# A change to a kernel

A Trainium2 kernel in raw Bass. Each change is traced through the code before it is run; then its result is given, and at the end why.

## The inputs

From the reference program:

~~~python
D_MODEL = 1024
BATCH = 1
SEQ = 512
DEPTH = 1
GRID_W = 64
CTX_LEN = 256
HEAD_DIM = 64
ATTN_HEADS = 8
ATTN_KV_HEADS = 2
GQA_GROUP = ATTN_HEADS // ATTN_KV_HEADS
RET_HEADS = 8
ATTN_WIDTH = ATTN_HEADS * HEAD_DIM
KV_WIDTH = ATTN_KV_HEADS * HEAD_DIM
RET_WIDTH = RET_HEADS * HEAD_DIM
MIX_WIDTH = ATTN_WIDTH + RET_WIDTH
IN_PROJ_WIDTH = ATTN_WIDTH + 2 * KV_WIDTH + 4 * RET_WIDTH
SPLITS = (ATTN_WIDTH, ATTN_WIDTH + KV_WIDTH, ATTN_WIDTH + 2 * KV_WIDTH,
          ATTN_WIDTH + 2 * KV_WIDTH + RET_WIDTH, ATTN_WIDTH + 2 * KV_WIDTH + 2 * RET_WIDTH,
          ATTN_WIDTH + 2 * KV_WIDTH + 3 * RET_WIDTH)
FFN_HIDDEN = -(-8 * D_MODEL // (3 * 256)) * 256
N_MOD = 6
QBLOCK = 128
RET_CHUNK = 128
ROPE_BASE = 10000.0
ATTN_SCALE = HEAD_DIM ** -0.5
EPS = 1e-6
N_MIXERS = 2
N_HY_LAYERS = (DEPTH + N_MIXERS - 1) // N_MIXERS
N_ML_LAYERS = DEPTH // N_MIXERS
SHORT_W = 3
HY_EMB_BANDS = 16
HY_EMB_DIM = 1 + 2 * HY_EMB_BANDS
HY_FILTER_WIDTH = 64
ML_HEADS = 4
def setup_inputs(seed=0):
    out = dict(first_inputs(seed))
    for name, value in second_inputs(seed + 1).items():
        if name != "x":
            out[name + "_2"] = value
    return out
def setup_inputs(seed=0):
    import zlib
    import numpy as np
    out = dict(_drawn_inputs(seed))
    spreads = {}
    factors = {'g_post_mix': 3.685,
     'g_pre_ffn': 2.929,
     'g_post_ffn': 3.753,
     'q_norm_g': 8.0,
     'k_norm_g': 8.0,
     'mod_b_2': 3.708,
     'norm_g_2': 8.0,
     'final_g_2': 19.845,
     'hy_b_in_2': 8.0,
     'hy_sc_b_2': 8.0,
     'hy_f_b1_2': 8.0,
     'hy_f_b2_2': 8.0,
     'hy_f_b3_2': 7.363,
     'hy_freq_2': 8.0,
     'hy_b_out_2': 200.0,
     'ffn_conv_b_2': 58.98}
    for name, (base, spread) in spreads.items():
        noise = np.random.default_rng([zlib.crc32(name.encode()), seed]).standard_normal(out[name].shape)
        drawn = base * np.exp(spread * noise) if base else spread * noise
        out[name] = jnp.asarray(drawn.astype(out[name].dtype))
    for name, factor in factors.items():
        out[name] = (out[name] * factor).astype(out[name].dtype)
    return out
~~~

## The kernel

This version passes the check below. Parts that the changes do not touch are left out, as marked.

~~~python
from contextlib import ExitStack
import numpy as np
import concourse.bass as bass
from concourse import mybir
F32 = mybir.dt.float32
F32R = mybir.dt.float32r
ALU = mybir.AluOpType
ACT = mybir.ActivationFunctionType
P = 128
D = 1024
KT = D // P
L = 512
LC = 256
LA = L + LC
HD = 64
# ... lines 16 to 21 left out
MODU = NCHUNK * KT
GRID_W = 64
ROWS = L // GRID_W
HYF = 64
BANDS = 16
EPS = 1e-6
# ... lines 28 to 39 left out
COL = {}
# ... lines 41 to 47 left out
DER = {}
# ... lines 49 to 52 left out
U1 = KT * P
# ... lines 54 to 58 left out
MRING = 3
MOD_ORDER = (8, 0, 9, 1, 10, 2, 11, 12, 3, 13, 14, 4, 15, 5, 6, 7)
MOD_ON_PE = 6
MOD_ROWS = (8, 9, 10, 11, 12, 13, 14, 15, 6, 7)
# ... lines 63 to 65 left out
RAW = 4
START, ORD, NUNIT, WIDTH = {}, {}, {}, {}
# ... lines 68 to 76 left out
        self.eng, self.sem, self.n, self.i, self.per = eng, sem, 0, None, 0
# ... lines 78 to 89 left out
def build(nc, xT, ctxT, cols, mats, w, rope, rdist, crow, mod_x, mod_w, mod_c, posT, fw, fwout, decay, fwd4, inv, out):
    def sb(name, at, shape, dt=F32):
        return nc.alloc_sbuf_tensor_at(name, shape, dt, offset=BASE + at)
    with ExitStack() as stack:
        BASE = (nc.sbuf_base + 63) // 64 * 64
        K = 1024
# ... lines 96 to 102 left out
        ones = sb("ones", o_mat, [P, P])
# ... lines 104 to 107 left out
        X = sb("X", o_x, [P, KT, L])
# ... lines 109 to 114 left out
        H = sb("H", o_h, [P, 2, KT, L], F32R)
        Y = sb("Y", o_h, [P, KT, L])
        o_r = o_h + 32 * K
        assert BASE + o_r + 102 * K <= nc.sbuf_usable_end, (BASE + o_r + 102 * K, nc.sbuf_usable_end)
        sqb = sb("sqb", o_t, [P, 2, L])
        rstd = sb("rstd", o_t + 4 * K, [P, L])
        rstdc = sb("rstdc", o_t + 16 * K, [P, LC])
        accc = sb("accc", o_t + 17 * K, [P, LC])
        tb = sb("tb", o_t + 6 * K, [P, 4, L])
        acc = sb("acc", o_t + 14 * K, [P, L])
        rtmp = sb("rtmp", o_t + 18 * K, [P, L])
# ... lines 126 to 166 left out
        mfirst = [sb(f"mfirst{i}", o_h + 4 * K * i, [P, U1]) for i in range(8)] + \
                 [sb(f"mfirst{i}", o_r + 24 * K + 4 * K * (i - 8), [P, U1]) for i in range(8, 12)]
        mring = [sb("mring0", o_t + 8 * K, [P, D]), sb("mring1", o_t + 16 * K, [P, D]), sb("mring2", o_r + 96 * K, [P, D])]
# ... lines 170 to 175 stand in the diff
        cva = sb("cva", o_t + 14 * K, [P, 2, ROWS, GRID_W])
        invt = sb("invt", o_r + 8 * K, [P, 4, 2, 256])
        dect = sb("dect", o_h + 16 * K, [P, 2, 4, 512])
# ... lines 179 to 202 left out
        PS = stack.enter_context(nc.psum_tensor("PS", [P, 8, 512], F32))
        def col(name, i=0, n=1):
            return colt[:, COL[name] + i:COL[name] + i + n]
        def der(name, i=0, n=1):
            return dert[:, DER[name] + i:DER[name] + i + n]
        def sem(name):
            return stack.enter_context(nc.semaphore(name))
# ... lines 210 to 221 left out
        s_out = sem("s_out")
        wload = [sem(f"wload{i}") for i in range(RAW)]
        w_hi = sem("w_hi")
# ... lines 225 to 235 stand in the diff
        s_pool = sem("s_pool")
        silu_c = sem("silu_c")
        f_mm, f_arg, f_sin = sem("f_mm"), sem("f_arg"), sem("f_sin")
        n_sq, n_acc, n_ss, n_rt = sem("n_sq"), sem("n_acc"), sem("n_ss"), sem("n_rt")
        n_rs, n_hi, n_h, n_x = sem("n_rs"), sem("n_hi"), sem("n_h"), sem("n_x")
        n_t = sem("n_t")
        n_fin = sem("n_fin")
        n_y = sem("n_y")
# ... lines 244 to 266 left out
        y_b, y_c, y_z, z_tr, z_n, z_f, z_e, z_b, z_y = (
            sem("y_b"), sem("y_c"), sem("y_z"), sem("z_tr"), sem("z_n"), sem("z_f"), sem("z_e"), sem("z_b"),
# ... lines 269 to 276 stand in the diff
        block = stack.enter_context(nc.Block())
        NCTX = 10
# ... lines 279 to 306 left out
        def shifted(tap):
            dy, dx = tap // 3 - 1, tap % 3 - 1
# ... lines 309 to 316 stand in the diff
            return len([j for j in range(k + 1) if j not in PE_SUMS])
        NH = {0: 0, 1: KT, 3: 2 * KT, 5: 3 * KT, 6: 4 * KT}
        NX = {2: 0, 4: KT}
        def last_tile(eng, k):
            eng.wait_ge(n_x if k in NX else n_h, (NX[k] if k in NX else NH[k]) + KT)
        def root_of(k):
            return rstdc[:, :] if k == 1 else rstd[:, :]
        def wait_tile(eng, k, kt):
# ... lines 325 to 339 left out
        def q_high(t, e):
            return H[:, 0, 2 + e, :] if t % 2 == 0 else QS1[:, 0, e, :]
        def q_low(t, e):
            return H[:, 1, 2 + e, :] if t % 2 == 0 else QS1[:, 1, e, :]
        def p_tile(v):
            return PA[:, v % 12, :] if v % 12 < 6 else PB[:, v % 12 - 6, :]
        def out_bank(t):
            return PS[:, 6 + t % 2, :]
        MOD_LEAD = 4
        def ffn_mods(y):
            first = 5 * (y // 4) + (0, 2, 3, 4)[y % 4]
            return [k for k in range(first, first + (2 if y % 4 == 0 else 1)) if k < MOD_C]
# ... lines 352 to 358 stand in the diff
                sp.dma_start(wraw[:, dst_slot, 0:WIDTH[name]], src).then_inc(wload[dst_slot], 16)
            def load_static(name, i):
                g = START[name] + i
                if g >= RAW:
                    split, ordinal = KIND[g - RAW]
                    if split:
                        sp.wait_ge(w_lo, ordinal + 1)
# ... lines 366 to 374 left out
            def load_loop(name, first, times):
                with sp.Fori(0, times) as i:
                    for u in range(RAW):
                        sp.wait_ge(w_lo, i * RAW + (ORD[name] + first + u - RAW + 1))
                        load(name, i, (START[name] + first + u) % RAW, w[name][i * RAW + (first + u)])
            sp.dma_start(colt[:, :], cols).then_inc(s_cols, 16)
            for v in range(2):
                sp.dma_start(crow_t[:, v, :], crow[:, 2 * v]).then_inc(s_crow, 16)
            def load_first(x):
# ... lines 384 to 390 stand in the diff
            for k0 in (0, KT // 2):
                sp.dma_start(X[:, k0:k0 + KT // 2, :], xT[:, k0:k0 + KT // 2]).then_inc(s_x, 16)
            for x in range(6, 13):
                load_first(x)
            sp.dma_start(Xc[:, :, :], ctxT).then_inc(s_xc, 16)
            for x in range(13, 16):
                load_first(x)
            for j, m in ((1, bones), (2, swap), (3, ident)):
                sp.dma_start(m[:, :], mats[j]).then_inc(s_small, 16)
# ... lines 400 to 406 stand in the diff
                    load_beside(i - 2)
                elif 7 <= i < 5 + MOD_W:
                    load_beside(i - 5)
                if i == 1:
                    sp.dma_start(posb[:, :], posT).then_inc(s_feat, 16)
                    sp.dma_start(fwb[:, :, :], fw).then_inc(s_feat, 16)
                if i == 2:
                    sp.dma_start(ropet[:, :, :], rope).then_inc(s_rope, 16)
                if i == 6:
                    sp.wait_ge(n_h, 2 * KT)
                    sp.dma_start(rd[:, :, :], rdist).then_inc(s_rd, 16)
            for i in range(MOD_B - MOD_W):
                load_static("mod_b", i)
            sp.wait_ge(r_q, NPAIR)
            sp.dma_start(crow_t[:, 1, :], crow[:, 1]).then_inc(s_crow, 16)
            for i in range(8):
# ... lines 423 to 429 stand in the diff
                else:
                    load_static("ffn_out", x - 2 * FT)
                    if x == 2 * FT + 7:
                        sp.wait_ge(w_done, ORD["ffn_out"])
                        sp.dma_start(dect[:, 0, :, :], decay[0]).then_inc(s_dec[0], 16)
                    elif x == 2 * FT + 9:
                        sp.wait_ge(m_rd, MOD_B + MOD_C)
                        sp.dma_start(fwo[0:HYF, :, :], fwout[0]).then_inc(s_hyc, 16)
# ... lines 438 to 454 left out
            load_loop("up", 0, 2 * FT // RAW)
            load_loop("down", 0, 4)
            for a, b in ((0, 3), (3, 5), (5, 7), (7, 8)):
                sp.wait_ge(n_fin, b)
                sp.dma_start(out[:, a:b], Y[:, a:b, :]).then_inc(s_out, 16)
            sp.wait_ge(s_out, 64)
# ... lines 461 to 469 stand in the diff
            o, g, n = ORD[name] + i, START[name] + i, WIDTH[name]
            k = 0 if r is None else r
# ... lines 472 to 478 stand in the diff
            o, g, n = ORD[name] + i, START[name] + i, WIDTH[name]
            k = 0 if r is None else r
            dve.wait_ge(w_hi, k * RAW + (o + 1))
            part_hi, part_lo = split_parts(name, i, r)
            nc.vector.tensor_tensor(part_lo, wraw[:, g % RAW, 0:n], part_hi.bitcast(F32), ALU.subtract).then_inc(w_lo, 1)
        def split_matmuls(pe, o, psum, h, kts, wk0, first, last, ready=None):
# ... lines 485 to 494 left out
        def pair_matmuls(pe, o, psums, h, ready, lag):
            for step in range(KT + lag):
                for u, kt in ((0, step), (1, step - lag)):
                    if not 0 <= kt < KT:
                        continue
                    if u == 0:
                        pe.wait_ge(ready[0], ready[1] + kt + 1)
                    for a, b in ((0, 0), (0, 1), (1, 0)):
                        mm = nc.tensor.matmul(psums[u], wsp[:, (o + u) % 2, a, kt * P:(kt + 1) * P], h[:, b, kt, :],
                                              start=kt == 0 and (a, b) == (0, 0),
                                              stop=kt == KT - 1 and (a, b) == (1, 0))
                    if kt == KT - 1:
                        mm.then_inc(w_done, 1)
        @block.tensor
        def _(pe):
# ... lines 510 to 533 left out
            def total(k):
                pe.wait_ge(n_acc, acc_base(k + 1))
                nc.tensor.matmul(PS[:, 6, :], ones[:, :], acc[:, :], start=True, stop=False)
                pe.wait_ge(n_sq, KT * (k + 1))
                nc.tensor.matmul(PS[:, 6, :], ones[:, :], sqb[:, (KT - 1) % 2, :], start=False, stop=True).then_inc(n_ss, 1)
# ... lines 539 to 553 left out
            def squares_total(k, kts=range(KT)):
                if k >= 2:
                    pe.wait_ge(n_rt, k)
                bank, n = (5, LC) if k == 1 else (6, L)
                for kt in kts:
                    q = k * KT + kt
                    pe.wait_ge(n_sq, q + 1)
                    nc.tensor.matmul(PS[:, bank, 0:n], ones[:, :], sqb[:, q % 2, 0:n], start=kt == 0,
                                     stop=kt == KT - 1).then_inc(n_acc, 1)
# ... lines 563 to 778 left out
            pe.wait_ge(a_lo, 3)
            for n in range(2):
# ... lines 781 to 787 stand in the diff
                    pe.wait_ge(w_lo, ORD["w_out"] + n + 1)
# ... lines 789 to 796 stand in the diff
                        mm = nc.tensor.matmul(psum, weights(a, kt), h[:, b, kt, cols_],
# ... lines 798 to 810 stand in the diff
            def half_total(half):
                cs, bank = half_of(half * KT), 6 - half
                pe.wait_ge(n_acc, acc_base(6) + 6)
# ... lines 814 to 826 stand in the diff
                def tiles(kts, half):
                    for kt in kts:
                        pe.wait_ge(n_h, 4 * KT + half * KT + kt + 1)
                        for u in range(2):
                            mm = half_matmuls(PS[:, u, half_of(half * KT)],
                                              lambda a, k: upw[:, u, a, k * P:(k + 1) * P], H, (kt,),
                                              half_of(half * KT), kt == 0, kt == KT - 1)
# ... lines 834 to 842 left out
            def pairs(name, normed, free_a, base_a, free_b, base_b):
                def four(i, first):
# ... lines 845 to 853 stand in the diff
                            pe.wait_ge(free, i * 2 + (base + u // 2 - 1))
                        split_matmuls(pe, ORD[name] + u, PS[:, u, :], H, range(KT), 0, True, True).then_inc(w_done, 1)
# ... lines 856 to 858 left out
            def down(name, base_h, free, base):
                def four(i, first, i_last=False):
# ... lines 861 to 990 left out
        def _(act):
# ... lines 992 to 995 left out
            def root(k):
                if k in PE_SUMS:
                    act.wait_ge(n_acc, acc_base(k + 1))
                else:
                    act.wait_ge(n_ss, totals(k))
                if k >= 2:
                    last_tile(act, k - 1)
                SC.activation(rtmp[:, :], PS[:, 6, :], ACT.Ln, bias=col("eps")).then_inc(n_rt, 1)
                act.wait_ge(n_rt, k + 1)
                SC.activation(rstd[:, :], rtmp[:, :], ACT.Exp, scale=-0.5).then_inc(n_rs, 1)
            def square(q, src, n=L):
                if q >= 2:
                    act.wait_ge(n_acc, acc_base(q // KT) + q % KT - 1)
                SC.activation(sqb[:, q % 2, 0:n], src, ACT.Square).then_inc(n_sq, 1)
            def high(k, kt, dst, shift, n=L):
                wait_tile(act, k, kt)
                SC.activation(dst, tb[:, (k * KT + kt) % 4, 0:n], ACT.Identity, bias=shift).then_inc(n_hi, 1)
            def mod_col(chunk, kt, which=0):
                a = DER["mod"] + 2 * (KT * chunk + kt) + which
                return dert[:, a:a + 1]
# ... lines 1016 to 1170 left out
            for e in range(2):
                _, other = head_rows(e)
                SC.activation(K2[other, e, :], KA[other, :], ACT.Identity, scale=0.0,
                              bias=colt[other, COL["sel"]:COL["sel"] + 1]).then_inc(a_kh, 1)
# ... lines 1175 to 1187 left out
            for h in range(8):
# ... lines 1189 to 1208 left out
                if h < 7:
                    shift_high(h + 1)
                else:
# ... lines 1212 to 1239 stand in the diff
                    j = u // 2
                    if u % 2 == 0:
                        if not first or u == 2:
# ... lines 1243 to 1280 left out
            def absolute(c):
                cs = slice(c * 512, (c + 1) * 512)
# ... lines 1283 to 1347 left out
            for j in range(KT):
# ... lines 1349 to 1351 left out
                SC.activation(yt[:, j % 2, :].rearrange("p (m r) -> p r m", r=2),
                              PS[:, inverse_bank(j), :].rearrange("p (r m) -> p r m", r=2), ACT.Copy,
                              scale=der("inv_norm", j)).then_inc(i_ev, 1)
# ... lines 1355 to 1358 left out
            for n in range(6):
# ... lines 1360 to 1363 left out
                SC.activation(hyt[:, n % 2, :], PS[:, n % 2, :], ACT.Identity, bias=der("p_hy", n),
                              scale=dert[:, DER["mod2"] + 2 * KT + n:DER["mod2"] + 2 * KT + n + 1]).then_inc(o_ev, 1)
                if n:
                    act.wait_ge(n_x, 2 * KT + n)
                    square(6 * KT + n - 1, X[:, n - 1, :])
            split_hi(act, "up", 0)
            act.wait_ge(n_x, 2 * KT + 6)
# ... lines 1371 to 1377 stand in the diff
                SC.activation(hyt[:, n % 2, half_of(half * KT)], PS[:, 2 * half + n % 2, 0:HL], ACT.Identity,
                              bias=der("p_hy", n),
                              scale=dert[:, DER["mod2"] + 2 * KT + n:DER["mod2"] + 2 * KT + n + 1]).then_inc(o_ev, 1)
# ... lines 1381 to 1401 stand in the diff
                    act.wait_ge(n_t, 6 * KT + i + 1)
                    SC.activation(H[:, 0, i % KT, half_of(i)], tb[:, i % 4, 0:HL], ACT.Identity,
                                  bias=mod2_col(3, i % KT)).then_inc(n_hi, 1)
            half_out(6, 0)
            split_hi(act, "up", 1)
# ... lines 1407 to 1425 left out
            def up_four(i, first, last):
                for u in range(4):
                    act.wait_ge(w_done, i * 4 + (ORD["up"] + u + 1))
                    j = u // 2
                    if u % 2 == 0:
                        SC.activation(der("taps", 9 * j, 9), colt[:, bass.ds(i * 18 + (COL["conv_w"] + 9 * j), 9)],
                                      ACT.Copy).then_inc(h_tp, 1)
                        SC.activation(cva[:, j, :, :].rearrange("p a b -> p (a b)"), PS[:, u, :], ACT.Copy,
                                      scale=colt[:, bass.ds(i * 18 + (COL["conv_w"] + 9 * j + 4), 1)]).then_inc(h_ct, 1)
# ... lines 1435 to 1443 left out
                    else:
                        act.wait_ge(h_cv, i * 2 + (j + 1))
                        act.wait_ge(h_val, i * 2 + (FT + j - 1))
                        SC.activation(sl[:, j, :], cva[:, j, :, :].rearrange("p a b -> p (a b)"), ACT.Silu,
                                      bias=colt[:, bass.ds(i * 2 + (COL["conv_b"] + j), 1)]).then_inc(h_sl, 1)
# ... lines 1449 to 1470 left out
        def _(pool):
            own = Own(pool, s_pool)
            PL = nc.gpsimd
            def sums(k, n=L, kts=range(KT)):
                for kt in kts:
                    if kt == KT - 1 and k in LAST_ON_PE:
                        continue
                    q = k * KT + kt
                    pool.wait_ge(n_sq, q + 1)
                    if kt == 0:
                        if k > 2:
                            pool.wait_ge(n_ss, totals(k - 1))
                        PL.tensor_copy(acc_of(k), sqb[:, q % 2, 0:n]).then_inc(n_acc, 1)
                    else:
                        pool.wait_ge(n_acc, acc_base(k) + kt)
                        PL.tensor_tensor(acc_of(k), acc_of(k), sqb[:, q % 2, 0:n], ALU.add).then_inc(n_acc, 1)
# ... lines 1487 to 1517 left out
            for t in range(NPAIR):
# ... lines 1519 to 1524 left out
                for e in range(2):
                    _, other = head_rows(e)
                    if t or e:
                        pool.wait_ge(a_zero, 2 * t + e)
                    else:
# ... lines 1530 to 1536 stand in the diff
        @block.vector
        def _(dve):
            own = Own(dve, s_dve)
            VE = nc.vector
            def stt(o, a, s, b, op0=ALU.mult, op1=ALU.add):
                return VE.scalar_tensor_tensor(out=o, in0=a, scalar=s, in1=b, op0=op0, op1=op1)
            def scaled(k, src, gain, kts, n=L):
# ... lines 1544 to 1550 left out
            def low(k, c, kt, h, shift, n=L):
                dve.wait_ge(n_hi, c + 1)
                stt(h[:, 1, kt, :], tb[:, kt % 4, 0:n], shift, h[:, 0, kt, :].bitcast(F32), ALU.add,
                    ALU.subtract).then_inc(n_h, 1)
# ... lines 1555 to 1559 left out
            def first_early(k, src, gain, use):
                scaled(k, src, gain, (0, 1))
                use(0)
                scaled(k, src, gain, (2, 3))
                use(1)
                for kt in range(2, KT):
                    scaled(k, src, gain, [kt + 2])
                    use(kt)
            def residual(k, kt):
                wait_tile(dve, k, kt)
                VE.tensor_tensor(X[:, kt, :], X[:, kt, :], tb[:, kt % 4, :], ALU.add).then_inc(n_x, 1)
# ... lines 1571 to 1576 left out
            def first_modulations(m):
                x = MOD_ORDER.index(m)
                first_landed(dve, x)
                for which in range(2):
                    done = 2 * MOD_ROWS.index(m) + which
# ... lines 1582 to 1614 left out
            def mod_col(chunk, kt, which=0):
                a = DER["mod"] + 2 * (KT * chunk + kt) + which
                return dert[:, a:a + 1]
# ... lines 1618 to 1689 left out
                ins.then_inc(r_q, 1)
            def modulation_row(m):
                k = m - 16 - MOD_B
# ... lines 1693 to 1706 stand in the diff
                else:
                    to, bias, which = der("mod2", m - MODU), col("b_mod2", m - MODU), 1
                VE.tensor_tensor_reduce((sink_w if m - 16 < MOD_W else sink)[:, :], unit, crow_t[:, which, :], 1.0, bias, ALU.mult, ALU.add,
# ... lines 1710 to 1883 left out
            split_lo(dve, "w_out", 0)
            split_lo(dve, "w_out", 1)
# ... lines 1886 to 1888 left out
            own(VE.tensor_tensor(der("p_mix", 0, KT), mod_pair(2, 0), col("g_post_mix", 0, KT), ALU.mult))
            stt(der("a_ffn", 0, KT), mod_pair(4, 0), 1.0, col("g_pre_ffn", 0, KT), ALU.add,
# ... lines 1891 to 1903 stand in the diff
                    for k in ffn_mods(4 * i + u):
                        modulation_row(16 + MOD_B + k)
                    j = u // 2
                    if u % 2:
                        dve.wait_ge(w_done, i * 4 + (ORD["ffn_in"] + u + 1))
                        dve.wait_ge(h_sl, i * 2 + (j + 1))
                        if not first or u == 3:
# ... lines 1911 to 1944 left out
            def filters(j):
                c, t, b = j // 4, j % 4, filter_bank(j)
                cs = slice(c * 512, (c + 1) * 512)
# ... lines 1948 to 2118 left out
            for n in range(6):
                split_lo(dve, "hy_out", n + 2)
                dve.wait_ge(o_ev, n + 1)
                VE.tensor_tensor(X[:, n, :], X[:, n, :], hyt[:, n % 2, :], ALU.add).then_inc(n_x, 1)
            split_lo(dve, "up", 0)
            def half_residual(n, half):
# ... lines 2125 to 2134 stand in the diff
                stt(tb[:, i % 4, 0:HL], X[:, i % KT, half_of(i)], der("a_ffn2", i % KT), rstd[:, half_of(i)], ALU.mult,
                    ALU.mult).then_inc(n_t, 1)
            def half_low(i):
                dve.wait_ge(n_hi, 4 * KT + i + 1)
                stt(H[:, 1, i % KT, half_of(i)], tb[:, i % 4, 0:HL], mod2_col(3, i % KT),
                    H[:, 0, i % KT, half_of(i)].bitcast(F32), ALU.add, ALU.subtract).then_inc(n_h, 1)
# ... lines 2141 to 2243 left out
    mm = np.arange(256)
# ... lines 2245 to 2273 left out
    w_out = a["w_out"][0]
    w_out = np.concatenate([w_out[heads], w_out[512:]], 0)
# ... lines 2276 to 2284 left out
    first = np.stack([mod1[m] if m < MOD_ON_PE else rows_a[m] for m in MOD_ORDER])
    weights = dict(
        mod_a=first[:RAW], mod_b=rows[MOD_W:MOD_B], w_in=units(w_in, order),
        w_out=units(w_out), ffn_in=units(a["w_ffn_in"][0], pair_order), ffn_out=half_units(a["w_ffn_out"][0]),
        hy_in=units(a["hy_w_in_2"][0], hy_order), hy_out=units(a["hy_w_out_2"][0]),
        up=units(a["ffn_w_up_2"][0], gate_first), down=half_units(a["ffn_w_down_2"][0]))
# ... lines 2291 to 2310 left out
        eps=np.full((P, 1), EPS, np.float32),
# ... lines 2312 to 2334 left out
~~~

## The check

Each version is built for the chip and then run in the instruction-level simulator with its race detector on. The run must end, and the outputs must be finite and agree with the reference within bounds. A version can fail by a data race, a semaphore race, a deadlock, NaN or inf, wrong values, a read of memory that it has not written, or a refusal by the build. The simulator fills memory that was never written with NaN and refuses most reads of bytes that still belong to an earlier tile.

## Change 1, to the kernel above

~~~diff
--- before.py
+++ after.py
@@ -170,6 +170,8 @@
         mwin = [sb("mwin0", o_r + 50 * K, [P, D]), sb("mwin1", o_r + 54 * K, [P, D])]
         sink_w = sb("sink_w", o_r + 81 * K, [P, D], mybir.dt.bfloat16)
         Ym = sb("Ym", o_r, [P, KT, L])
+        wox = [sb(f"wox{i}", o_r + at * K, [P, 2, U1], F32R) for i, at in enumerate((16, 44, 52, 60))]
+        wfx = [sb(f"wfx{i}", o_r + at * K, [P, 2, U1], F32R) for i, at in enumerate((24, 32, 68, 76))]
         hid = sb("hid", o_r, [P, 2, FT, L], F32R)
         sl = sb("sl", o_t, [P, 2, L])
         hv = sb("hv", o_t + 4 * K, [P, 2, L])
@@ -225,11 +227,9 @@
         w_lo = sem("w_lo")
         w_done = sem("w_done")
         a_md = sem("a_md")
-        mfirst_on = [sem(f"mfirst_on{i}") for i in range(12)]
+        mod_on = [sem(f"mod_on{i}") for i in range(12)]
         mod_done = sem("mod_done")
         m_rd = sem("m_rd")
-        mw_on = [sem("mw_on0"), sem("mw_on1")]
-        mload = [sem(f"mload{i}") for i in range(MRING)]
         crow_on = sem("crow_on")
         s_act = sem("s_act")
         s_dve = sem("s_dve")
@@ -269,8 +269,9 @@
             sem("z_y"))
         i_mm, i_ev, i_val, i_hi, i_h = sem("i_mm"), sem("i_ev"), sem("i_val"), sem("i_hi"), sem("i_h")
         o_ev = sem("o_ev")
-        t_mm, t_x, t_sq, t_ss, t_rt, t_rs = (sem("t_mm"), sem("t_x"), sem("t_sq"), sem("t_ss"), sem("t_rt"),
-                                             sem("t_rs"))
+        e_mm, e_y, e_sq, e_acc, e_ss = sem("e_mm"), sem("e_y"), sem("e_sq"), sem("e_acc"), sem("e_ss")
+        e_rt, e_rs, e_t, e_x, e_hi, e_h = (sem("e_rt"), sem("e_rs"), sem("e_t"), sem("e_x"), sem("e_hi"),
+                                           sem("e_h"))
         k_abs, k_sum, k_inv = sem("k_abs"), sem("k_sum"), sem("k_inv")
         m_lg, g_rs, g_val, g_gate = sem("m_lg"), sem("g_rs"), sem("g_val"), sem("g_gate")
         m_arg = sem("m_arg")
@@ -309,8 +310,8 @@
             to = (slice(max(0, -dy), ROWS - max(0, dy)), slice(max(0, -dx), GRID_W - max(0, dx)))
             of = (slice(max(0, dy), ROWS - max(0, -dy)), slice(max(0, dx), GRID_W - max(0, -dx)))
             return to, of
-        PE_SUMS = (0, 1, 3)
-        LAST_ON_PE = (2, 4, 5, 6, 7)
+        PE_SUMS = (0, 1)
+        LAST_ON_PE = (2, 3, 4, 5, 6, 7)
         def acc_base(k):
             return sum(KT - 1 if j in LAST_ON_PE else KT for j in range(k))
         def totals(k):
@@ -352,7 +353,7 @@
         def first_unit(x):
             return wraw[:, x, 0:U1] if x < RAW else mfirst[x - RAW][:, :]
         def first_landed(eng, x):
-            eng.wait_ge(wload[x] if x < RAW else mfirst_on[x - RAW], 16)
+            eng.wait_ge(wload[x] if x < RAW else mod_on[x - RAW], 16)
         @block.sync
         def _(sp):
             def load(name, i, dst_slot, src):
@@ -384,7 +385,7 @@
                 if x < RAW:
                     load("mod_a", x, x, w["mod_a"][x])
                 else:
-                    sp.dma_start(mfirst[x - RAW][:, :], mod_x[x - RAW]).then_inc(mfirst_on[x - RAW], 16)
+                    sp.dma_start(mfirst[x - RAW][:, :], mod_x[x - RAW]).then_inc(mod_on[x - RAW], 16)
             sp.dma_start(ones[:, :], mats[0]).then_inc(s_small, 16)
             for x in range(6):
                 load_first(x)
@@ -400,7 +401,7 @@
             def load_beside(k):
                 if k >= 2:
                     sp.wait_ge(m_rd, k - 1)
-                sp.dma_start(mwin[k % 2][:, :], mod_w[k]).then_inc(mw_on[k % 2], 16)
+                sp.dma_start(mwin[k % 2][:, :], mod_w[k]).then_inc(mod_on[MRING + k % 2], 16)
             for i in range(22):
                 load_static("w_in", i)
                 if i in (2, 3):
@@ -423,7 +424,7 @@
                 load_static("w_out", i)
             def load_mod(k):
                 sp.wait_ge(m_rd, MOD_B + k - MRING + 1)
-                sp.dma_start(mring[k % MRING][:, :], mod_c[k]).then_inc(mload[k % MRING], 16)
+                sp.dma_start(mring[k % MRING][:, :], mod_c[k]).then_inc(mod_on[k % MRING], 16)
             for x in range(2 * FT + 16):
                 if x < 2 * FT:
                     load_static("ffn_in", x)
@@ -461,9 +462,13 @@
         HL = L // 2
         def half_of(i):
             return slice(0, HL) if i < KT else slice(HL, L)
-        def split_parts(name, i, r):
+        def split_parts(name, i, r=None):
             if name == "up" and r is None and i < 2:
                 return upw[:, i, 0, :], upw[:, i, 1, :]
+            if name == "w_out" and i >= 4:
+                return wox[i - 4][:, 0, :], wox[i - 4][:, 1, :]
+            if name == "ffn_in" and r is None and i < 4:
+                return wfx[i][:, 0, :], wfx[i][:, 1, :]
             o, n = ORD[name] + i, WIDTH[name]
             return wsp[:, o % 2, 0, 0:n], wsp[:, o % 2, 1, 0:n]
         def split_hi(act, name, i, r=None, after=None):
@@ -472,7 +477,8 @@
             act.wait_ge(wload[g % RAW], k * 16 + 16 * (g // RAW + 1))
             if after is not None:
                 act.wait_ge(w_done, after)
-            elif o >= 2 and not (name == "up" and r is None and i < 2):
+            elif o >= 2 and not (r is None and (name == "up" and i < 2 or name == "w_out" and i >= 4
+                                                or name == "ffn_in" and i < 4)):
                 act.wait_ge(w_done, k * RAW + (o - 1))
             nc.scalar.activation(split_parts(name, i, r)[0], wraw[:, g % RAW, 0:n], ACT.Copy).then_inc(w_hi, 1)
         def split_lo(dve, name, i, r=None):
@@ -781,7 +787,7 @@
                 pe.wait_ge(w_lo, ORD["w_out"] + n + 1)
                 split_matmuls(pe, ORD["w_out"] + n, PS[:, n, :], H, (4, 5, 6, 7, 0, 1, 2), 0, True, False)
             pe.wait_ge(a_lo, 4)
-            for n in range(8):
+            for n in range(4):
                 if n < 2:
                     mm = split_matmuls(pe, ORD["w_out"] + n, PS[:, n, :], H, (3,), 0, False, True)
                 else:
@@ -789,8 +795,6 @@
                     pe.wait_ge(n_y, n - 1)
                     mm = split_matmuls(pe, ORD["w_out"] + n, PS[:, n % 2, :], H, range(KT), 0, True, True)
                 mm.then_inc(w_done, 1)
-            total(2)
-            squares_total(3)
             def half_matmuls(psum, weights, h, kts, cols_, first, last):
                 for kt in kts:
                     for a, b in ((0, 0), (0, 1), (1, 0)):
@@ -798,13 +802,80 @@
                                               start=first and kt == kts[0] and (a, b) == (0, 0),
                                               stop=last and kt == kts[-1] and (a, b) == (1, 0))
                 return mm
+            def mix_total(k, half):
+                cs, bank = half_of(half * KT), PS[:, 6 + half, 0:HL]
+                if k == 3:
+                    pe.wait_ge((e_rt, n_rt)[half], (1, 3)[half])
+                if half == 0:
+                    pe.wait_ge(e_acc, 3 if k == 2 else 9)
+                else:
+                    pe.wait_ge(n_acc, acc_base(3) + (0 if k == 2 else 6))
+                nc.tensor.matmul(bank, ones[:, :], acc[:, cs], start=True, stop=False)
+                if k == 3:
+                    pe.wait_ge((e_sq, n_sq)[half], (11, 3 * KT + 7)[half])
+                    nc.tensor.matmul(bank, ones[:, :], sqb[:, 0, cs], start=False,
+                                     stop=False).then_inc((e_acc, n_acc)[half], 1)
+                pe.wait_ge((e_sq, n_sq)[half], (4 if k == 2 else 12, (k + 1) * KT)[half])
+                nc.tensor.matmul(bank, ones[:, :], sqb[:, 1, cs], start=False,
+                                 stop=True).then_inc((e_ss, n_ss)[half], 1)
+            def out_half(n, half, kts):
+                hi, lo = split_parts("w_out", n)
+                if kts[0] == 0:
+                    if half == 0:
+                        pe.wait_ge(w_lo, ORD["w_out"] + n + 1)
+                    if n >= 6:
+                        pe.wait_ge((e_y, n_y)[half], (n - 5, n - 1)[half])
+                    elif half:
+                        pe.wait_ge(e_y, n - 1)
+                mm = half_matmuls(PS[:, 4 + n % 2, 0:HL], lambda a, kt: (hi, lo)[a][:, kt * P:(kt + 1) * P], H, kts,
+                                  half_of(half * KT), kts[0] == 0, kts[-1] == KT - 1)
+                if kts[-1] == KT - 1:
+                    mm.then_inc((e_mm, w_done)[half], 1)
+            for n in range(4, 8):
+                out_half(n, 0, range(KT))
+            for n in range(4, 8):
+                if n == 4:
+                    out_half(n, 1, range(0, 2))
+                    mix_total(2, 0)
+                    out_half(n, 1, range(2, KT))
+                elif n == 7:
+                    out_half(n, 1, range(0, 5))
+                    mix_total(3, 0)
+                    out_half(n, 1, range(5, KT))
+                else:
+                    out_half(n, 1, range(KT))
+            def first_ffn_units():
+                def tile(u, kt, half):
+                    hi, lo = split_parts("ffn_in", u)
+                    mm = half_matmuls(PS[:, u, half_of(half * KT)],
+                                      lambda a, k: (hi, lo)[a][:, k * P:(k + 1) * P], H, (kt,),
+                                      half_of(half * KT), kt == 0, kt == KT - 1)
+                    if half and kt == KT - 1:
+                        mm.then_inc(w_done, 1)
+                pe.wait_ge(w_lo, ORD["ffn_in"] + 4)
+                pe.wait_ge(n_y, 4)
+                for kt in range(KT):
+                    pe.wait_ge(e_h, kt + 1)
+                    for u in range(4):
+                        tile(u, kt, 0)
+                    if kt == 0:
+                        mix_total(2, 1)
+                mix_total(3, 1)
+                for step in range(KT + 3):
+                    if step < KT:
+                        pe.wait_ge(n_h, 2 * KT + step + 1)
+                        for u in (0, 1):
+                            tile(u, step, 1)
+                    if step >= 3:
+                        for u in (2, 3):
+                            tile(u, step - 3, 1)
             def last_out_units():
                 def weights(n):
                     return lambda a, kt: wsp[:, (ORD["hy_out"] + n) % 2, a, kt * P:(kt + 1) * P]
                 for n in (6, 7):
                     pe.wait_ge(w_lo, ORD["hy_out"] + n + 1)
                     pe.wait_ge(o_ev, n - 1)
-                    half_matmuls(PS[:, n % 2, 0:HL], weights(n), H, range(KT), half_of(0), True, True).then_inc(t_mm, 1)
+                    half_matmuls(PS[:, n % 2, 0:HL], weights(n), H, range(KT), half_of(0), True, True).then_inc(e_mm, 1)
                 half_matmuls(PS[:, 2, 0:HL], weights(6), H, range(KT), half_of(KT), True, True).then_inc(w_done, 1)
                 half_total(0)
                 half_matmuls(PS[:, 3, 0:HL], weights(7), H, range(KT), half_of(KT), True, True).then_inc(w_done, 1)
@@ -814,13 +885,13 @@
                 nc.tensor.matmul(PS[:, bank, 0:HL], ones[:, :], acc[:, cs], start=True, stop=False)
                 for n in (6, 7):
                     if half == 0:
-                        pe.wait_ge(t_sq, n - 5)
+                        pe.wait_ge(e_sq, n + 7)
                     else:
                         pe.wait_ge(n_sq, 6 * KT + n + 1)
                     mm = nc.tensor.matmul(PS[:, bank, 0:HL], ones[:, :], sqb[:, n % 2, cs], start=False, stop=n == 7)
                     if half == 0:
                         if n == 7:
-                            mm.then_inc(t_ss, 1)
+                            mm.then_inc(e_ss, 1)
                     else:
                         mm.then_inc(n_acc if n == 6 else n_ss, 1)
             def first_up_units():
@@ -845,9 +916,8 @@
                     if first and name == "up":
                         first_up_units()
                     elif first:
-                        pe.wait_ge(w_lo, ORD[name] + 2)
-                        pair_matmuls(pe, ORD[name], [PS[:, 0, :], PS[:, 1, :]], H, (n_h, normed), 3)
-                    for u in range(2 if first else 0, 4):
+                        first_ffn_units()
+                    for u in range(0 if not first else 2 if name == "up" else 4, 4):
                         pe.wait_ge(w_lo, i * 4 + (ORD[name] + u + 1))
                         if not first:
                             free, base = (free_a, base_a) if u % 2 == 0 else (free_b, base_b)
@@ -1212,28 +1282,89 @@
                     split_hi(act, "w_out", 1)
             inverse_sum(7)
             att_high(3)
-            for n in range(8):
+            for n in range(4):
                 act.wait_ge(w_done, ORD["w_out"] + n + 1)
-                if n + 2 < 8:
+                if n < 2:
                     split_hi(act, "w_out", n + 2)
                 square(2 * KT + n, PS[:, n % 2, :])
                 SC.activation(Ym[:, n, :], PS[:, n % 2, :], ACT.Copy).then_inc(n_y, 1)
-            root(2)
-            split_hi(act, "ffn_in", 0)
-            for kt in range(KT):
-                act.wait_ge(n_x, kt + 1)
-                square(3 * KT + kt, X[:, kt, :])
-                if kt == 2:
+                if n == 1:
+                    split_hi(act, "w_out", 4)
+                    split_hi(act, "w_out", 5)
+                elif n == 2:
+                    split_hi(act, "w_out", 6)
+                    split_hi(act, "w_out", 7)
+                    split_hi(act, "ffn_in", 0)
                     split_hi(act, "ffn_in", 1)
-            root(3)
-            for kt in range(KT):
-                high(3, kt, H[:, 0, kt, :], mod_col(3, kt))
+                elif n == 3:
+                    split_hi(act, "ffn_in", 2)
+                    split_hi(act, "ffn_in", 3)
+            def out_evict(n, half):
+                cs = half_of(half * KT)
+                if half == 0:
+                    act.wait_ge(e_mm, n - 3)
+                else:
+                    act.wait_ge(w_done, ORD["w_out"] + n + 1)
+                if half or n < 6:
+                    act.wait_ge(n_acc, acc_base(2) + n - 1)
+                else:
+                    act.wait_ge(e_acc, n - 5)
+                SC.activation(sqb[:, n % 2, cs], PS[:, 4 + n % 2, 0:HL], ACT.Square).then_inc((e_sq, n_sq)[half], 1)
+                SC.activation(Ym[:, n, cs], PS[:, 4 + n % 2, 0:HL], ACT.Copy).then_inc((e_y, n_y)[half], 1)
+            def mix_squares(half, kts):
+                cs = half_of(half * KT)
+                for kt in kts:
+                    act.wait_ge((e_x, n_x)[half], kt + 1)
+                    if kt == 1:
+                        act.wait_ge((e_ss, n_ss)[half], (1, totals(2))[half])
+                    else:
+                        act.wait_ge((e_acc, n_acc)[half], (max(3, kt + 2), acc_base(3) + max(0, kt - 1))[half])
+                    SC.activation(sqb[:, kt % 2, cs], X[:, kt, cs], ACT.Square).then_inc((e_sq, n_sq)[half], 1)
+            def mix_root(k, half):
+                cs = half_of(half * KT)
+                act.wait_ge((e_ss, n_ss)[half], (k - 1, totals(k))[half])
+                if k == 3:
+                    act.wait_ge((e_x, n_x)[half], KT)
+                else:
+                    last_tile(act, 1)
+                rt, rs = ((e_rt, e_rs), (n_rt, n_rs))[half]
+                SC.activation(rtmp[:, cs], PS[:, 6 + half, 0:HL], ACT.Ln, bias=col("eps")).then_inc(rt, 1)
+                act.wait_ge(rt, (k - 1, k + 1)[half])
+                SC.activation(rstd[:, cs], rtmp[:, cs], ACT.Exp, scale=-0.5).then_inc(rs, 1)
+            def mix_highs(half, kts):
+                for kt in kts:
+                    act.wait_ge((e_t, n_t)[half], (KT + kt + 1, 3 * KT + kt + 1)[half])
+                    SC.activation(H[:, 0, kt, half_of(half * KT)], tb[:, kt % 4, 0:HL], ACT.Identity,
+                                  bias=mod_col(3, kt)).then_inc((e_hi, n_hi)[half], 1)
+            out_evict(4, 0)
+            split_hi(act, "ffn_in", 4, after=ORD["w_out"] + 3)
+            out_evict(5, 0)
+            split_hi(act, "ffn_in", 5, after=ORD["w_out"] + 4)
+            out_evict(6, 0)
+            out_evict(7, 0)
+            mix_root(2, 0)
+            out_evict(4, 1)
+            mix_squares(0, range(0, 3))
+            out_evict(5, 1)
+            mix_squares(0, range(3, 6))
+            out_evict(6, 1)
+            mix_squares(0, range(6, KT))
+            mix_root(3, 0)
+            out_evict(7, 1)
+            mix_highs(0, range(0, 3))
+            mix_root(2, 1)
+            mix_highs(0, range(3, KT))
+            mix_squares(1, range(KT))
+            mix_root(3, 1)
+            mix_highs(1, range(KT))
             act.wait_ge(s_crow, 48)
             SC.activation(crow_t[:, 1, :], crow_t[:, 1, :], ACT.Silu).then_inc(crow_on, 1)
             def ffn_four(i, first, last):
                 for u in range(4):
                     act.wait_ge(w_done, i * 4 + (ORD["ffn_in"] + u + 1))
-                    if not (last and u >= 2):
+                    if first:
+                        pass
+                    elif not (last and u >= 2):
                         split_hi(act, "ffn_in", u + 2, i)
                     else:
                         split_hi(act, "ffn_out", u - 2)
@@ -1371,7 +1502,7 @@
             square(6 * KT + 5, X[:, 5, :])
             def half_out(n, half):
                 if half == 0:
-                    act.wait_ge(t_mm, n - 5)
+                    act.wait_ge(e_mm, n - 1)
                 else:
                     act.wait_ge(w_done, ORD["hy_out"] + n + 1)
                 act.wait_ge(n_x, 2 * KT + n - 1)
@@ -1381,21 +1512,21 @@
             def half_square(n, half):
                 cs = half_of(half * KT)
                 if half == 0:
-                    act.wait_ge(t_x, n - 5)
+                    act.wait_ge(e_x, n + 3)
                     act.wait_ge(n_acc, acc_base(6) + n - 1)
                 else:
                     act.wait_ge(n_x, 2 * KT + n + 1)
-                SC.activation(sqb[:, n % 2, cs], X[:, n, cs], ACT.Square).then_inc(t_sq if half == 0 else n_sq, 1)
+                SC.activation(sqb[:, n % 2, cs], X[:, n, cs], ACT.Square).then_inc(e_sq if half == 0 else n_sq, 1)
             def half_root(half):
                 cs = half_of(half * KT)
                 if half == 0:
-                    act.wait_ge(t_ss, 1)
+                    act.wait_ge(e_ss, 3)
                     last_tile(act, 5)
                 else:
                     act.wait_ge(n_ss, totals(6))
-                rt, rs = (t_rt, t_rs) if half == 0 else (n_rt, n_rs)
+                rt, rs = (e_rt, e_rs) if half == 0 else (n_rt, n_rs)
                 SC.activation(rtmp[:, cs], PS[:, 6 - half, 0:HL], ACT.Ln, bias=col("eps")).then_inc(rt, 1)
-                act.wait_ge(rt, 1 if half == 0 else 7)
+                act.wait_ge(rt, 3 if half == 0 else 7)
                 SC.activation(rstd[:, cs], rtmp[:, cs], ACT.Exp, scale=-0.5).then_inc(rs, 1)
             def half_highs(first, last):
                 for i in range(first, last):
@@ -1530,7 +1661,31 @@
                         pool.wait_ge(r_dm, 1)
                     PL.memset(q_low(t, e)[other, :].bitcast(F32), 0.0).then_inc(a_zero, 1)
             pool.wait_ge(a_zero, 8)
-            sums(2)
+            sums(2, kts=range(4))
+            def mix_add(k, half, kt):
+                cs, n = half_of(half * KT), kt % 2
+                pool.wait_ge((e_sq, n_sq)[half], ((kt - 3 if k == 2 else kt + 5), k * KT + kt + 1)[half])
+                done = (e_acc, n_acc)[half]
+                if k == 3 and kt == 0:
+                    pool.wait_ge((e_ss, n_ss)[half], (1, totals(2))[half])
+                    PL.tensor_copy(acc[:, cs], sqb[:, n, cs]).then_inc(done, 1)
+                else:
+                    if k == 2 and kt == 4:
+                        pool.wait_ge(n_acc, acc_base(2) + 4)
+                    else:
+                        pool.wait_ge(done, (kt - 4 if k == 2 else kt + 3, acc_base(k) + kt)[half])
+                    PL.tensor_tensor(acc[:, cs], acc[:, cs], sqb[:, n, cs], ALU.add).then_inc(done, 1)
+            for kt in (4, 5, 6):
+                mix_add(2, 0, kt)
+            mix_add(2, 1, 4)
+            for kt in (0, 1, 2):
+                mix_add(3, 0, kt)
+            mix_add(2, 1, 5)
+            for kt in (3, 4, 5):
+                mix_add(3, 0, kt)
+            mix_add(2, 1, 6)
+            for kt in range(6):
+                mix_add(3, 1, kt)
             sums(4)
             sums(6, kts=range(6))
             sums(7)
@@ -1693,14 +1848,14 @@
                 if m > 16:
                     dve.wait_ge(m_rd, m - 16)
                 if m - 16 < MOD_W:
-                    dve.wait_ge(mw_on[m % 2], 16 * ((m - 16) // 2 + 1))
+                    dve.wait_ge(mod_on[MRING + m % 2], 16 * ((m - 16) // 2 + 2))
                     unit = mwin[m % 2][:, :]
                 elif k < 0:
                     g = START["mod_b"] + m - 16 - MOD_W
                     dve.wait_ge(wload[g % RAW], 16 * (g // RAW + 1))
                     unit = wraw[:, g % RAW, 0:U1]
                 else:
-                    dve.wait_ge(mload[k % MRING], 16 * (k // MRING + 1))
+                    dve.wait_ge(mod_on[k % MRING], 16 * (k // MRING + 2))
                     unit = mring[k % MRING][:, :]
                 if m < MODU:
                     to, bias, which = dert[:, DER["mod"] + 2 * m:DER["mod"] + 2 * m + 1], col("b_mod", 2 * m), 0
@@ -1891,13 +2046,48 @@
                 ALU.mult).then_inc(m_gain, 1)
             for n in range(2, 8):
                 split_lo(dve, "w_out", n)
-            first_early(2, Ym, "p_mix", lambda kt: residual(2, kt))
-            split_lo(dve, "ffn_in", 0)
-            split_lo(dve, "ffn_in", 1)
-            first_early(3, X, "a_ffn", lambda kt: low(3, 2 * KT + kt, kt, H, mod_col(3, kt)))
+            for n in range(6):
+                split_lo(dve, "ffn_in", n)
+            def mix_scaled(k, half, kt):
+                cs = half_of(half * KT)
+                if kt == 0:
+                    dve.wait_ge((e_rs, n_rs)[half], (k - 1, k + 1)[half])
+                if kt >= 4:
+                    used, n = (((e_x, 0), (n_x, 0)), ((e_h, 0), (n_h, 2 * KT)))[k - 2][half]
+                    dve.wait_ge(used, n + kt - 3)
+                elif k == 3:
+                    dve.wait_ge((e_x, n_x)[half], kt + 5)
+                elif half:
+                    dve.wait_ge(e_h, kt + 5)
+                stt(tb[:, kt % 4, 0:HL], (Ym if k == 2 else X)[:, kt, cs], der("p_mix" if k == 2 else "a_ffn", kt),
+                    rstd[:, cs], ALU.mult, ALU.mult).then_inc((e_t, n_t)[half], 1)
+            def mix_residual(half, kt):
+                cs = half_of(half * KT)
+                dve.wait_ge((e_t, n_t)[half], (kt + 1, 2 * KT + kt + 1)[half])
+                VE.tensor_tensor(X[:, kt, cs], X[:, kt, cs], tb[:, kt % 4, 0:HL],
+                                 ALU.add).then_inc((e_x, n_x)[half], 1)
+            def mix_low(half, kt):
+                cs = half_of(half * KT)
+                dve.wait_ge((e_hi, n_hi)[half], (kt + 1, 2 * KT + kt + 1)[half])
+                stt(H[:, 1, kt, cs], tb[:, kt % 4, 0:HL], mod_col(3, kt), H[:, 0, kt, cs].bitcast(F32), ALU.add,
+                    ALU.subtract).then_inc((e_h, n_h)[half], 1)
+            for half in range(2):
+                for k, use in ((2, mix_residual), (3, mix_low)):
+                    mix_scaled(k, half, 0)
+                    mix_scaled(k, half, 1)
+                    use(half, 0)
+                    mix_scaled(k, half, 2)
+                    mix_scaled(k, half, 3)
+                    use(half, 1)
+                    for kt in range(2, KT):
+                        if kt + 2 < KT:
+                            mix_scaled(k, half, kt + 2)
+                        use(half, kt)
             def ffn_four(i, first, last):
                 for u in range(4):
-                    if not (last and u >= 2):
+                    if first:
+                        pass
+                    elif not (last and u >= 2):
                         split_lo(dve, "ffn_in", u + 2, i)
                     else:
                         split_lo(dve, "ffn_out", u - 2)
@@ -2125,10 +2315,10 @@
                 cs = half_of(half * KT)
                 dve.wait_ge(o_ev, n + 1 + 2 * half)
                 VE.tensor_tensor(X[:, n, cs], X[:, n, cs], hyt[:, n % 2, cs],
-                                 ALU.add).then_inc(t_x if half == 0 else n_x, 1)
+                                 ALU.add).then_inc(e_x if half == 0 else n_x, 1)
             def half_scaled(i):
                 if i == 0:
-                    dve.wait_ge(t_rs, 1)
+                    dve.wait_ge(e_rs, 3)
                 elif i == KT:
                     dve.wait_ge(n_rs, 7)
                 dve.wait_ge(n_h, 4 * KT + i - 3)
~~~

### Trace

1. The diff in order.
   - `wox` (four 8 KiB buffers at o_r+16, 44, 52, 60 K) and `wfx` (o_r+24, 32, 68, 76 K) are added.
   - `mfirst_on`, `mw_on` and `mload` merge into `mod_on[12]`. The `t_*` semaphores become `e_*`.
   - `PE_SUMS` loses 3 and `LAST_ON_PE` gains 3.
   - SP's DMA increments move to `mod_on`.
   - `split_parts` and `split_hi` route w_out 4..7 and ffn_in 0..3 to the new buffers.
   - PE runs w_out 4..7 by halves in banks 4 and 5, totals in banks 6 and 7, and ffn_in 0..3 in banks 0..3.
   - ACT, Pool and DVE get half-width versions of norms 2 and 3.
   - The hyena tail's `e_*` thresholds are shifted, and the modulation waits get `+ 2`.

2. Splits. w_out 2 and 3 use `wsp` and wait for w_out 0 and 1 through `w_done`. w_out 4..7 use `wox0..3`, with no previous weight in them. ffn_in 4 takes the even slot last read by w_out 2, and `after=ORD["w_out"] + 3` is w_out 2's completion. ffn_in 5 waits for w_out 3. In the first group of four both engines `pass`. At i=1, u=0, index 2 gives unit 6. Every unit is split once, in ordinal order, and the `w_hi`/`w_lo` counts agree.

3. Space. `hid` is 2 x 22 x 2 KiB = 88 KiB, with its low plane starting at 44 K. `wfx0` covers high tiles 12..15, `wfx2` low tiles 12..15 and `wfx3` low tiles 16..19. The first group only produces tiles 0 and 1, at 0..4 K and 44..48 K, in dead `Ym` and `wox1`. The new buffers end at o_r+84 K, inside the asserted 102 K. The attention buffers' offsets are left out. The first `wox` write follows w_out 1, whose last matmuls follow `a_lo` 4.

4. PSUM. `out_half(6, 0)` reuses bank 4 after `e_y` 1. `out_half(4, 1)` waits for `e_y` 3, which is unit 6's eviction, and n=5 waits for 4. `out_half(6, 1)` waits for `n_y` 5, after unit 4's second half is copied. Banks 0..3 wait for `n_y` 4. In each ffn bank the half 0 group ends before half 1 starts, so the second group's clearing of written bits hits no open sum. This bank reuse is ordered.

5. Sums. `acc_base(2)` = 16 and `acc_base(3)` = 23. Pool's first four sums bring `n_acc` to 20, and half 0 tiles 4, 5, 6 bring `e_acc` to 3. `out_evict(4, 0)` waits for 19, which is tile 2 read from sqb slot 0. n=5 waits for 20, n=6 for `e_acc` 1 and n=7 for 2. In half 1, n=4..7 wait for 19, 20, 21, 22. In norm 3 half 0, kt=0 waits for `e_acc` 3, kt=1 for `e_ss` 1, kt=2 for 4 and kt=7 for 9. Pool reaches 9 at tile 5, and PE gives 10. Each slot is free before it is rewritten.

6. Could the interleaving deadlock? Pool's `mix_add(2, 1, 4)` needs `out_evict(4, 1)`, which ACT runs after `mix_root(2, 0)`. PE gives that root between kt 0..1 and kt 2..7 of unit 4's second half. PE's `mix_total(3, 0)` sits in unit 7's second half and needs nothing from that half's eviction. `mix_total(2, 1)` comes after `e_h` 1, and ACT has issued high tiles 0..2 by then. No cycle appears in the printed lines. SP's modulation loads after `ffn_in` are left out, so whether one holds back ffn_in 5 is undecided.

7. `tb` and H. Half 0 of norm 3 writes H columns 0:256 after ACT has seen `e_mm` 4, so all first-half reads have ended. PE's second-half reads use other columns. `tb` slots for half 1 wait for `e_h` 5..8, the last four low parts. These are closed.

8. Tail counts. The mix leaves `e_mm` 4, `e_x` 8, `e_sq` 12, and `e_ss`, `e_rt` and `e_rs` at 2. The tail waits for `e_mm` 5 and 6 (`n - 1`), `e_x` 9 and 10 (`n + 3`), `e_sq` 13 and 14 (`n + 7`), and 3 for the rest. All agree.

9. `mod_on`. `load_first(7)` runs `sp.dma_start(mfirst[x - RAW][:, :], ...)` with `mod_on[3]`, and its reader waits `eng.wait_ge(... mod_on[x - RAW], 16)`. `load_beside(0)` increments `mod_on[MRING + k % 2]`, also index 3. Its DVE reader waits for 16*(0+2) = 32, which the sum meets correctly. Is the earlier wait for 16 ordered before the second DMA? `load_beside` waits for `m_rd` only `if k >= 2`. It is called at w_in unit 2, whose load reuses the wraw slot of first unit 2. The release of that slot concerns x=2, not x=7.

10. The same happens for x=8 (m=3, below `MOD_ON_PE`) and `load_beside(1)` on `mod_on[4]` at i=3, behind first unit 3 at most. The Trainium skill's DMA page states that up to 16 engines finish independently, that completion is not FIFO per issuing engine, and that two in-flight DMAs sharing a semaphore can let a wait pass before the first has landed. A wait for 16 can thus be met partly by `mwin0`'s increments while `mfirst[3]` is incomplete. Before the change, `mw_on` kept them apart. The exact release wait in `load_static` is left out, and only a wait far beyond x=2 there would close this.

11. The other merge, `mod_on[k % MRING]` for mring, comes in the ffn phase behind `m_rd` at least MOD_B - 2, long after x=4..6 were consumed. Its thresholds 32, 48 and so on match one earlier increment of 16. That merge is safe.

12. The weight, PSUM and norm reordering traces clean. The weak place is `mod_on[3]` and `mod_on[4]`, where unordered increments from a second DMA can meet the wait for 16 on the first. It is met early, in the modulation phase. The forecast is a semaphore race, with doubt left by the omitted wait.

Verdict before the run: it fails with a semaphore race (chance of passing: 42 in 100).

### Result

The version failed with a semaphore race.

~~~text
SemaphoreRace: DVE (I-7362) waits for semaphore $125 mod_on3 >= 16, which can be met by SP (I-186) (incremented it to 16) and also by SP (I-207) (incremented it to 32): on hardware the wait may pass after either.
~~~

## Trying a fix

Step 9 found this fault: I-7362 is DVE's wait for 16 on `mod_on[3]`, SP's I-186 fills `mfirst[3]`, and I-207 is `load_beside(0)`. Step 10's `mod_on[4]` has the same slip. SP must see each first load land before reusing its semaphore; no extra semaphore is needed.

~~~diff
--- before.py
+++ after.py
@@ -402,4 +402,6 @@
                 if k >= 2:
                     sp.wait_ge(m_rd, k - 1)
+                else:
+                    sp.wait_ge(mod_on[MRING + k], 16)
                 sp.dma_start(mwin[k % 2][:, :], mod_w[k]).then_inc(mod_on[MRING + k % 2], 16)
             for i in range(22):
~~~

Both second increments now follow the 16 that the first readers count, so neither wait can be met by them. SP issued `load_first(7)` and `load_first(8)` earlier, so its new waits need no other engine and add no cycle. Counts and space are unchanged. A second fault may have been hidden: left-out modulation loads could delay `ffn_in` 5, and the new half-width norms are untested. A pass is more likely than not. Chance of passing: 70 in 100.

The patched version deadlocked.

~~~text
DeadlockException: Deadlock detected!
simulate(): machine quiescent with 52 timeline(s) still parked — deadlock:
  core 0 I-2627: parked on DeviceAcquire { device: Engine { engine: PE, component: WAIT_STAGE }, role: OTHER, parts: DeviceParts { mask: 65535, mode: 0 } }
  core 0 I-2627: parked on SemWait { wait: SyncWait { sync_type: semaphore, id: 235, ant_name: Some("e_y"), wait_mode: sem_ge_imm, wait_value: Some(3), wait_reg: None }, receive_overhead_ns: 29 }
  core 0 I-2628: parked on DeviceAcquire { device: Engine { engine: PE, component: WAIT_STAGE }, role: OTHER, parts: DeviceParts { mask: 65535, mode: 0 } }
  core 0 I-2629: parked on DeviceAcquire { device: Engine { engine: PE, component: WAIT_STAGE }, role: OTHER, parts: DeviceParts { mask: 65535, mode: 0 } }
[cut]
~~~

### A second try, on top of the first

The first fault is gone; a deadlock it hid now shows. The message is cut. PE's I-2627 waits for `e_y` 3 in `out_half(4, 1)`, unit 6's eviction. PE has passed `out_half(7, 0)`, which waits for `e_y` 2, so ACT has finished `out_evict(5, 0)`. Before `out_evict(6, 0)` stands only `split_hi(act, "ffn_in", 5, ...)`; Pool's `e_acc` 1 has its inputs. `w_done` is met, so its `wload` is missing. SP's release by `ffn_in` 1 is met, so a left-out wait after `ffn_in` 4's load likely holds SP, probably for norm 3's end, since `mring0` overlaps `tb`. That end needs unit 6. The change moved unit 5's split ahead of the norms; step 6 left this open. Both its halves must return to the first group's `u == 3`.

~~~diff
--- before.py
+++ after.py
@@ -1342,5 +1342,4 @@
             split_hi(act, "ffn_in", 4, after=ORD["w_out"] + 3)
             out_evict(5, 0)
-            split_hi(act, "ffn_in", 5, after=ORD["w_out"] + 4)
             out_evict(6, 0)
             out_evict(7, 0)
@@ -1365,5 +1364,5 @@
                 for u in range(4):
                     act.wait_ge(w_done, i * 4 + (ORD["ffn_in"] + u + 1))
-                    if first:
+                    if first and u < 3:
                         pass
                     elif not (last and u >= 2):
@@ -2049,5 +2048,5 @@
             for n in range(2, 8):
                 split_lo(dve, "w_out", n)
-            for n in range(6):
+            for n in range(5):
                 split_lo(dve, "ffn_in", n)
             def mix_scaled(k, half, kt):
@@ -2088,5 +2087,5 @@
             def ffn_four(i, first, last):
                 for u in range(4):
-                    if first:
+                    if first and u < 3:
                         pass
                     elif not (last and u >= 2):
~~~

At `u == 3` the index `u + 2` names unit 5, as before the change. Its `w_done` threshold is units 0 to 3, already awaited there, and `first_ffn_units` needs only four `w_lo` splits. Unit 4 demonstrably loads early. Ordinals and slots stay in order, and group 1 still starts at unit 6. The left-out SP wait is inferred, and later half-width code has not yet run to its end, so a third fault remains possible. Chance of passing: 72 in 100.

The patched version passed the check.

The run confirms that both faults are gone in simulation; nothing ran on a chip. It did not test the four split hunks singly, or prove the guessed wait in SP's left-out lines. The two patches together cure both faults, giving up only unit 5's early split. "SP must see each first load land" is too strong: ordering the second increment after the reader's wait would also do. So is "must return": if the guessed wait is what holds SP, placing it after `ffn_in` 5's load could also serve.

## Why change 1 failed

Two rules decide the case. The first comes from the message: a wait must not be met by an increment that it does not count in place of one that it does. An uncounted increment is safe when it is ordered after the wait, or after the increments that the wait counted. SP's added wait supplies the second form. Before the change, `mfirst_on` and `mw_on` kept the two loads on separate semaphores.

The second rule lies behind the deadlock: engines that take their instructions in order must not wait on each other in a ring. A split placed ahead of a norm makes that norm depend on the weight's load, so the load may not stand behind anything that the norm produces. Before the change, ffn_in 5 was split at `u == 3` of the first group, after both norms. That SP's load stood behind such a wait remains an inference.

A chip can be harmed by the first fault: the Trainium skill's DMA page says partial completions of two in-flight DMAs sharing a semaphore can fill the count early. No run shown here produced wrong modulation values.

The trace in hindsight. The forecast of a semaphore race was right. Steps 9 and 10 decided it; they rested on the left-out release lines of `load_static`, and the result settles that these do not order the pair on `mod_on[3]`. Step 10's pair on `mod_on[4]` is not named by the message; the patched version gates it in the same line.

Step 6's doubt about ffn_in 5 proved well placed: the second run deadlocked, and the version without the early split passed. Step 12's clause that the weight reordering "traces clean" is therefore false.

One clause of step 6 is false as well: when `e_h` reaches 1, ACT need not have issued high tiles 0..2, because high tile 2 waits for `e_t` 11, which DVE raises only after the low part that gives `e_h` 1. `mix_total(2, 1)` does not wait for those tiles, so this slip had no part in the deadlock.

Step 11's finding on `mring` agrees with the patched version, which keeps the `m_rd` wait and the `+ 2` thresholds and passes.

To carry over. When a change merges DMA semaphores, list every pair of DMAs that now share one where the earlier reader's wait does not count the later increment, and look for the wait that orders the later increment after that wait, or after the increments that it counted; matching thresholds alone do not order them. When a change moves a weight's use earlier, also check what stands ahead of its load in the issuing queue.
